# A change to a kernel

A Trainium2 kernel in raw Bass. Each change is traced through the code before it is run; then its result is given, and at the end why.

## The inputs

From the reference program:

~~~python
D_MODEL = 1024
BATCH = 1
SEQ = 512
DEPTH = 2
HEAD_DIM = 64
N_MIXERS = 4
N_HEADS_TOTAL = D_MODEL // HEAD_DIM
G = N_HEADS_TOTAL // N_MIXERS
HW = G * HEAD_DIM
MIX_WIDTH = N_MIXERS * HW
Q_BLOCK = 128
MOBA_BLOCK = 256
MOBA_TOPK = 3
MOBA_QCHUNK = 64
MLA_Q_RANK = D_MODEL // 4
MLA_KV_RANK = D_MODEL // 8
MLA_NOPE_DIM = HEAD_DIM
MLA_ROPE_DIM = HEAD_DIM // 2
MLA_V_DIM = HEAD_DIM
ROPE_THETA = 10000.0
DIL_PAIRS = ((128, 1), (512, 4), (2048, 16))
N_ALIBI_HEADS = 2 * G
D_FF = 256 * (-(-(8 * D_MODEL) // (3 * 256)))
RMS_EPS = 1e-6
NEG_INF = -1e30
MIX_SPLIT_WIDTHS = (HW, HW, HW, HW, HW, HW, G, MLA_Q_RANK, MLA_KV_RANK, MLA_ROPE_DIM, HW, HW, HW)
IN_WIDTH = sum(MIX_SPLIT_WIDTHS)
SPLIT_POINTS = tuple(int(v) for v in np.cumsum(MIX_SPLIT_WIDTHS)[:-1])
kernel_name = 'hymba_style_moba_fox_mla_dilated_macaron'
_drawn_inputs = setup_inputs
def setup_inputs(seed: int = 0) -> dict:
    key = jax.random.key(seed)
    ks = jax.random.split(key, 18)
    f32 = jnp.float32
    L, D = DEPTH, D_MODEL
    def w(k, shape, fan_in):
        return jax.random.normal(k, shape, f32) * fan_in ** -0.5
    def gain(k, shape):
        return 1.0 + 0.1 * jax.random.normal(k, shape, f32)
    return {
        'x': jax.random.normal(ks[0], (BATCH, SEQ, D), f32),
        'norm_ffn1': gain(ks[1], (L, D)),
        'ffn1_gate': w(ks[2], (L, D, D_FF), D),
        'ffn1_up': w(ks[3], (L, D, D_FF), D),
        'ffn1_down': w(ks[4], (L, D_FF, D), D_FF),
        'norm_mix': gain(ks[5], (L, D)),
        'w_in': w(ks[6], (L, D, IN_WIDTH), D),
        'forget_bias': jax.random.uniform(ks[7], (L, G), f32, 1.0, 4.0),
        'mla_q_norm': gain(ks[8], (L, MLA_Q_RANK)),
        'mla_kv_norm': gain(ks[9], (L, MLA_KV_RANK)),
        'w_uq': w(ks[10], (L, MLA_Q_RANK, G * (MLA_NOPE_DIM + MLA_ROPE_DIM)), MLA_Q_RANK),
        'w_ukv': w(ks[11], (L, MLA_KV_RANK, G * (MLA_NOPE_DIM + MLA_V_DIM)), MLA_KV_RANK),
        'w_out': w(ks[12], (L, MIX_WIDTH, D), MIX_WIDTH),
        'norm_ffn2': gain(ks[13], (L, D)),
        'ffn2_gate': w(ks[14], (L, D, D_FF), D),
        'ffn2_up': w(ks[15], (L, D, D_FF), D),
        'ffn2_down': w(ks[16], (L, D_FF, D), D_FF),
        'norm_final': gain(ks[17], (D,)),
    }
def setup_inputs(seed=0):
    import zlib
    import numpy as np
    out = dict(_drawn_inputs(seed))
    spreads = {}
    factors = {'mla_q_norm': 5.824, 'mla_kv_norm': 3.174}
    for name, (base, spread) in spreads.items():
        noise = np.random.default_rng([zlib.crc32(name.encode()), seed]).standard_normal(out[name].shape)
        drawn = base * np.exp(spread * noise) if base else spread * noise
        out[name] = __import__('jax').numpy.asarray(drawn.astype(out[name].dtype))
    for name, factor in factors.items():
        out[name] = (out[name] * factor).astype(out[name].dtype)
    return out
~~~

## The kernel

This version passes the check below. Parts that the changes do not touch are left out, as marked.

~~~python
from contextlib import ExitStack
import numpy as np
import concourse.bass as bass
from concourse import mybir
F32 = mybir.dt.float32
F32R = mybir.dt.float32r
ALU = mybir.AluOpType
ACT = mybir.ActivationFunctionType
P = 128
D = 1024
T = 512
DEPTH = 2
KD = D // P
QT = T // P
HD = 64
G = 4
HW = G * HD
FF = 256 * (-(-(8 * D) // (3 * 256)))
KF = FF // P
Q_RANK, KV_RANK, ROPE = D // 4, D // 8, HD // 2
EPS = 1e-6
# ... lines 22 to 28 stand in the diff
CKV = CQ + Q_RANK
CKR = CKV + KV_RANK
DQ = CKR + ROPE
DK, DV = DQ + HW, DQ + 2 * HW
BLK = 256
GU_STEPS = FF // BLK
DN_K = (8, 8, KF - 16)
DN_PAIRS = D // BLK
DN_STEPS = 3 * DN_PAIRS // 2
FFN_STEPS = GU_STEPS + DN_STEPS
MIX_STEPS = 8
LAYER_STEPS = 2 * FFN_STEPS + MIX_STEPS
MIX0, FFN2 = FFN_STEPS, FFN_STEPS + MIX_STEPS
MIX_HEAD_OUTS = 14
MIX_OUTS = 30
U_FFN1, U_MIX, U_LQ, U_LKV = 0, 1, 2, 3
U_VT = {"C": 4, "A": 6, "B": 10, "D": 14}
U_OT = {"C": 8, "A": 12, "B": 16, "D": 18}
U_FFN2 = 20
LAYER_USES = 21
NORMS = 5
N_FFN1, N_MIX, N_LQ, N_LKV, N_FFN2 = range(NORMS)
LAYER_X = 3 * KD
ORDER = "CABD"
ROWS = {"A": 0, "B": 2, "C": 4, "D": 6}
# ... lines 54 to 64 left out
TRI = [P * i * (i + 1) // 2 for i in range(QT + 1)]
TRT = [0, T, 2 * T, 2 * T - P]
def mix_out(s, p, o=0):
    base = {0: 0, 1: 4}.get(s, 14 + 4 * (s - 2))
# ... lines 69 to 74 stand in the diff
    return [slots[m] for slots, m in ((LATER, n - 1), (SCORED, n)) if m in slots]
def head_out(n):
    return ORDER[n // G], n % G
def raw_dmas(slot, s):
    return s + 1 + (slot == 1) * (s >= MIX0) + (s >= MIX0 + 1)
def build(nc, a, out):
    ctx = ExitStack()
    with ctx:
        def sb(name, shape, dt=F32):
            return ctx.enter_context(nc.sbuf_tensor(name, shape, dt))
        def sem(name):
            return ctx.enter_context(nc.semaphore(name))
        x = sb("x", [P, KD, T])
        xg_hi = sb("xg_hi", [P, KD, T], F32R)
# ... lines 89 to 91 left out
        lo = [sb(f"panel_lo{p}", [P, 8 * P], F32R) for p in range(4)]
        rs = sb("rs", [P, T])
        tmp = [sb(f"tmp{j}", [P, T]) for j in range(2)]
        act = [sb(f"act{j}", [P, T]) for j in range(2)]
        sel = sb("sel", [P, G, P], F32R)
        dec = sb("dec", [P, T], F32R)
        tab = [sb(f"tab{j}", [P, T]) for j in range(2)]
# ... lines 99 to 105 stand in the diff
        fbias = sb("fbias", [P, DEPTH])
        gate = sb("gate", [P, T])
        sel_col = sb("sel_col", [P, G])
        start = -(-nc.sbuf_base // 32) * 32
        sb("region", [P, 2 * KF * T])
        def at(name, offset, shape, dt=F32):
            return nc.alloc_sbuf_tensor_at(name, shape, dt, offset=start + 4 * offset)
        x_rows = at("x_rows", 0, [P, QT, D])
        y_rows = at("y_rows", 0, [P, QT, D])
        gain_rows = at("gain_rows", QT * D, [P, P])
# ... lines 116 to 122 left out
        lat_sq = at("lat_sq", 9 * T, [P, 3, T])
        lat_rs = at("lat_rs", 12 * T, [P, 2, T])
        rot = at("rot", 14 * T, [P, 2, T])
        o1 = 2 * KD * T
        q1 = at("q1", o1, [P, G, T])
        k1 = at("k1", o1 + 4 * T, [P, G, T])
# ... lines 129 to 135 left out
        o_rows = at("o_rows", o2 + 4 * TRI[QT], [P, QT, HW])
        QKV = {"C": (q1, k1, v1), "B": (q1, k1, v1), "A": (q2, k2, v2), "D": (q2, k2, v2)}
        k_misc = at("k_misc", o1 + 14 * T, [P, T])
# ... lines 139 to 147 stand in the diff
        raw_in = [sem(f"raw_in{r}") for r in range(2)]
        hi_ready = sem("hi_ready")
        lo_ready = sem("lo_ready")
# ... lines 151 to 153 left out
        x_ready = sem("x_ready")
        xg_hi_ready = sem("xg_hi_ready")
        xg_lo_ready = sem("xg_lo_ready")
        sq_ready = sem("sq_ready")
        sq_summed = sem("sq_summed")
        small_full = sem("small_full")
        small_free = sem("small_free")
        ln_done = sem("ln_done")
        guess = sem("guess")
        newton = sem("newton")
        rs_ready = sem("rs_ready")
# ... lines 165 to 170 left out
        lat_sq_ready = sem("lat_sq_ready")
        lat_hi_ready = sem("lat_hi_ready")
        lat_lo_ready = sem("lat_lo_ready")
        lat_summed = sem("lat_summed")
# ... lines 175 to 180 stand in the diff
        s_full = sem("s_full")
        logits_ready = sem("logits_ready")
        exp_ready = sem("exp_ready")
# ... lines 184 to 231 left out
        def each_piece(how, dst, src):
            if how[0] == "h":
                return [(dst(how)[:, k], src[:, k]) for k in range(how[1])]
# ... lines 235 to 258 stand in the diff
                    sp.dma_start(d, s).then_inc(raw_in[r], 16)
            def cols(w, l, c, n=BLK):
                tiles = w.shape[1] // P
                at_ = slice(c, c + n) if isinstance(c, int) else bass.ds(c, n)
                return w.rearrange("l (k p) n -> p (l k) n", p=P)[:, bass.ds(l * tiles, tiles), at_]
            def ffn_in(l, s0, name):
                with sp.Fori(0, GU_STEPS) as i:
                    for r, w in enumerate(("gate", "up")):
                        block_in(l, s0 + i, r, [cols(a[f"{name}_{w}"], l, i * BLK)], [rawv(r, KD, 0, BLK)])
                for b in range(3 * DN_PAIRS):
                    pair, third = b // 3, b % 3
                    src = cols(a[f"{name}_down"], l, pair * BLK)[:, 8 * third:8 * third + DN_K[third], :]
# ... lines 271 to 292 left out
            for d in range(KD):
                sp.wait_ge(y_ready, d + 1)
                sp.dma_start(out.rearrange("o (q p) d -> p (o q) d", p=P)[:, :, P * d:P * (d + 1)],
                             y_rows[:, :, P * d:P * (d + 1)]).then_inc(y_out, 16)
# ... lines 297 to 313 stand in the diff
                w_hi, w_lo = pan(hi[p], kp + k, width), pan(lo[p], kp + k, width)
                for j in range(k):
                    for t, (w, v) in enumerate(((w_hi, rhs_hi), (w_hi, rhs_lo), (w_lo, rhs_hi))):
                        mm = pe.matmul(dst, w[:, kp + j, col:col + n], v[:, k0 + j, :],
                                       start=first and j == 0 and t == 0, stop=last and j == k - 1 and t == 2)
                return mm
# ... lines 320 to 328 stand in the diff
                    pe.wait_ge(xg_lo_ready, l * LAYER_X + KD * nth + j + 1)
                    mm = products(dst, p, 1, xg_hi, xg_lo, j == 0, j == KD - 1, k0=j, kp=j)
                return mm
            def ffn(l, s0, nth, use):
                def gate_up(i, first=False):
                    for p in range(4):
# ... lines 335 to 343 left out
                        if first and p == 0:
                            pe.wait_ge(sq_summed, (l * 3 + nth + 1) * (KD - 1))
# ... lines 346 to 349 left out
                for b in range(3 * DN_PAIRS):
# ... lines 351 to 353 left out
                    for h in range(2):
                        p = 2 * (b % 2) + h
                        panel_ready(l, s0 + GU_STEPS + b // 2, p)
                        if third == 0 and pair:
                            pe.wait_ge(x_ready, l * LAYER_X + KD * (nth + 1) + 2 * pair + h - 1)
                        products(bank[4 + h][:], p, DN_K[third], a_hi, a_lo, third == 0, third == 2,
                                 k0=8 * third).then_inc(panel_used, 1)
            def project(l, m, p, ks=range(KD)):
                j = mix_out(m, p)
                b, former = out_bank(j)
                n = 2 * ROPE + G if (m, p) == (0, 3) else P
                if ks[0] == 0:
                    panel_ready(l, MIX0 + m, p)
                    if former >= 0:
                        pe.wait_ge(out_free, l * MIX_OUTS + former + 1)
                mm = products(bank[b][0:n, :], p, len(ks), xg_hi, xg_lo, ks[0] == 0, ks[-1] == KD - 1, n=n,
                              k0=ks[0], kp=ks[0])
                if ks[-1] == KD - 1:
                    mm.then_inc(panel_used, 1)
            def project_out(l, d, ks):
                p = d % 4
                if ks[0] == 0:
                    panel_ready(l, MIX0 + 6 + d // 4, p)
                    if d >= 4:
                        pe.wait_ge(x_ready, l * LAYER_X + 2 * KD + d - 3)
# ... lines 379 to 382 left out
            def up_project(l, p):
# ... lines 384 to 386 left out
                for o in range(4):
                    b, former = out_bank(mix_out(1, p, o))
                    pe.wait_ge(out_free, l * MIX_OUTS + former + 1)
                    mm = products(bank[b][:], p, k, lat_hi, lat_lo, True, True, col=P * o, width=2 * HW, k0=k0)
                    mm.then_inc(panel_used if o == 3 else up_full, 1)
# ... lines 392 to 403 stand in the diff
                q, k, _ = QKV[mixer]
                r0, rows, tile = (0, HD + ROPE, h) if mixer == "C" else (HD * (h % 2), HD, h // 2)
                e = 4 * n + i
# ... lines 407 to 411 left out
                dst = bank[S_BANK[i % 2]][:, 0:w]
# ... lines 413 to 416 left out
            def turn_probs(l, n, kts):
                for kt in kts:
                    for i in range(kt, QT):
                        dst, c = (PT_ODD, TRT[kt] - TRT[1] - P * kt) if kt % 2 else (PT_EVEN, 0)
                        last = pe.transpose(dst[:, c + P * i:c + P * (i + 1)],
                                            prob[n % 2][:, TRI[i] + P * kt:TRI[i] + P * (kt + 1)], ident[:])
                last.then_inc(pt_full, 1)
            def weigh_values(l, n):
# ... lines 425 to 428 left out
                if h == 0:
                    pe.wait_ge(small_free, l * LAYER_USES + U_VT[mixer] + 2)
                if n:
                    pe.wait_ge(o_ready, l * HEADS + n)
                for i in range(QT):
                    for kt in range(i + 1):
                        c = TRT[kt] + P * (i - kt)
                        last = pe.matmul(O_BANK[:, HD * i:HD * (i + 1)], probT[n % 2][:, c:c + P],
                                         v[:, kt, HD * h:HD * (h + 1)], start=kt == 0, stop=kt == i)
                last.then_inc(o_full, 1)
            def turn_values(l, mixer, pair):
# ... lines 440 to 445 left out
                for q in range(QT):
                    last = pe.transpose(SMALL[:, P * q:P * (q + 1)], tmp[pair][:, P * q:P * (q + 1)], ident[:])
                last.then_inc(small_full, 1)
            def turn_outputs(l, mixer, pair, dst=SMALL):
# ... lines 450 to 452 left out
                for q in range(QT):
                    last = pe.transpose(dst[:, P * q:P * (q + 1)],
                                        o_rows[:, q, P * pair:P * (pair + 1)], ident[:])
                last.then_inc(small_full, 1)
# ... lines 457 to 461 left out
            def attend(l, n):
# ... lines 463 to 469 left out
                    turn_probs(l, n - 1, [1, 3])
                if n >= 2:
                    weigh_values(l, n - 2)
# ... lines 473 to 478 stand in the diff
                first_products(l, 1, bank[0][:], 0).then_inc(panel_used, 1)
                pe.wait_ge(sq_summed, (l * 3 + 2) * (KD - 1))
                sum_squares(l, U_MIX, act[0][:])
                for p in (1, 2, 3):
# ... lines 483 to 491 stand in the diff
                project(l, 2, 0)
                for n in range(HEADS):
                    for i in range(QT):
                        if n in SCORED:
                            project(l, *SCORED[n], ks=range(2 * i, 2 * i + 2))
# ... lines 497 to 511 left out
                pe.wait_ge(small_free, l * LAYER_USES + U_OT["D"] + 2)
# ... lines 513 to 517 left out
            pe.wait_ge(sq_summed, (3 * DEPTH + 1) * (KD - 1))
            pe.wait_ge(small_free, DEPTH * LAYER_USES)
            pe.matmul(SMALL[:], ones[:], act[0][:], start=True, stop=True).then_inc(small_full, 1)
            for d in range(KD):
# ... lines 522 to 524 left out
                for q in range(QT):
                    last = pe.transpose(bank[d % 2][:, P * q:P * (q + 1)], tmp[d % 2][:, P * q:P * (q + 1)], ident[:])
                last.then_inc(z_turned, 1)
        @block.scalar
        def _(sc):
            def split_hi(l, s, p, step=None):
                step = s if step is None else step
                sc.wait_ge(panel_used, l * (4 * LAYER_STEPS) + step * 4 + p + 1)
                r = p // 2
                sc.wait_ge(raw_in[r], l * (16 * raw_dmas(r, LAYER_STEPS - 1)) + step * 16
                           + 16 * (raw_dmas(r, s) - s))
                for how, src in pieces(s, p):
                    for d, v in each_piece(how, lambda h_: place(hi[p], h_), src):
                        last = sc.activation(d, v, ACT.Copy)
                last.then_inc(hi_ready, 1)
            def x_tile(m, d, g):
                sc.wait_ge(x_ready, m * KD + d + 1)
                sc.activation(xg_hi[:, d, :], x[:, d, :], ACT.Copy, scale=gain[:, g]).then_inc(xg_hi_ready, 1)
                if d >= 3:
                    sc.wait_ge(sq_summed, m * (KD - 1) + d - 2)
# ... lines 545 to 555 stand in the diff
                        split_hi(l, following, p, step)
                        f = l * (2 * KF) + (KF if s0 else 0) + i * 2 + p % 2 + 1
                        if first and p == 0:
                            norm_guess(l, nrm)
                        if p < 2:
                            sc.wait_ge(gated, f)
                            sc.activation(tmp[p][:], tmp[p][:], ACT.Silu).then_inc(silu_ready, 1)
                        else:
                            sc.wait_ge(a_ready, f)
                            sc.activation(a_hi[:, bass.ds(i * 2 + p - 2, 1), :],
                                          act[p - 2][:].unsqueeze(1), ACT.Copy).then_inc(a_hi_ready, 1)
# ... lines 567 to 570 left out
                for b in range(3 * DN_PAIRS):
                    s = s0 + GU_STEPS + b // 2
                    for h in range(2):
                        if s + 1 < s0 + FFN_STEPS or after:
                            split_hi(l, s + 1, 2 * (b % 2) + h)
                        if b % 3 == 2:
# ... lines 577 to 583 stand in the diff
                    sc.wait_ge(o_full, l * HEADS + n - 1)
                sc.activation(probT[n % 2][:, TRT[1]:TRT[1] + T], PT_ODD[:], ACT.Copy).then_inc(pt_odd, 1)
            def outputs_hi(l, mixer, pair, src=SMALL):
                sc.wait_ge(small_full, l * LAYER_USES + U_OT[mixer] + pair + 1)
                sc.activation(mix_hi[:, ROWS[mixer] + pair, :], src[:], ACT.Copy).then_inc(mix_hi_ready, 1)
            def table_in(which, j):
                sc.dma_start(tab[j][:], a["c_tables"][which]).then_inc(tab_in[j], 16)
# ... lines 591 to 602 stand in the diff
                ffn(l, 0, 0, N_FFN1, True)
                table_in(1, 0)
                table_in(2, 1)
                for p in range(4):
                    split_hi(l, MIX0 + 1, p)
                    if p == 0:
# ... lines 609 to 618 stand in the diff
                for n in range(HEADS + 1):
                    if n < HEADS:
                        for i in range(QT):
                            sc.wait_ge(logits_ready, l * (4 * HEADS) + 4 * n + i + 1)
                            pr = prob[n % 2][:, TRI[i]:TRI[i + 1]]
                            sc.activation(pr, pr, ACT.Exp, scale=-1.0, bias=neg_max[:, n % 2, i:i + 1],
                                          accum_out=row_sum[:, n % 4, i:i + 1]).then_inc(exp_ready, 1)
# ... lines 626 to 634 left out
                    if n == 1:
                        sc.wait_ge(gate_step, l * 9 + 2)
                        g_ = gate[0:G, :]
                        sc.activation(g_, g_, ACT.Exp).then_inc(gate_exp, 1)
                        sc.wait_ge(gate_exp, l * 2 + 1)
                        sc.activation(g_, g_, ACT.Ln, bias=ones[0:G, 0:1]).then_inc(gate_exp, 1)
# ... lines 641 to 651 left out
            for d in range(KD):
                sc.wait_ge(z_turned, d + 1)
                sc.activation(y_rows[:, :, P * d:P * (d + 1)],
                              bank[d % 2][:].rearrange("p (q c) -> p q c", q=QT), ACT.Copy).then_inc(y_ready, 1)
        @block.gpsimd
        def _(po):
            def add_squares(m):
                for d in range(1, KD):
                    po.wait_ge(sq_ready, m * KD + d + 1)
                    if d > 1:
                        po.wait_ge(sq_summed, m * (KD - 1) + d - 1)
                    po.tensor_tensor(act[0][:], act[0][:], tmp[d % 2][:], ALU.add).then_inc(sq_summed, 1)
            def ffn(l, second, nth, nrm):
                with po.Fori(0, GU_STEPS) as i:
                    for j in range(2):
                        po.wait_ge(rs_ready, l * NORMS + nrm + 1)
                        po.wait_ge(silu_ready, l * (2 * KF) + (KF if second else 0) + i * 2 + j + 1)
                        po.tensor_tensor(tmp[j][:], tmp[j][:], rs[:], ALU.mult).then_inc(silu_scaled, 1)
                add_squares(l * 3 + nth + 1)
            add_squares(0)
            with po.Fori(0, DEPTH) as l:
                ffn(l, False, 0, N_FFN1)
                po.wait_ge(lat_sq_ready, l * 3 + 2)
                po.tensor_tensor(lat_sq[:, 0, :], lat_sq[:, 0, :], lat_sq[:, 1, :], ALU.add).then_inc(lat_summed, 1)
                for j in range(2):
                    po.wait_ge(out_free, l * MIX_OUTS + mix_out(1, 2, 2 + j) + 1)
                    po.wait_ge(tab_in[j], l * 80 + 16)
                    po.tensor_tensor(rot[:, j, :], rot[:, j, :], tab[j][:], ALU.mult).then_inc(rope_mul, 1)
# ... lines 680 to 682 left out
        def _(dv):
            def split_lo(l, s, p, step=None):
                step = s if step is None else step
                dv.wait_ge(hi_ready, l * (4 * LAYER_STEPS) + step * 4 + p + 1)
                for how, src in pieces(s, p):
                    for (d, v), (h_, _) in zip(each_piece(how, lambda q: place(lo[p], q), src),
                                               each_piece(how, lambda q: place(hi[p], q), src)):
                        last = dv.tensor_tensor(d, v, h_.bitcast(F32), ALU.subtract)
                last.then_inc(lo_ready, 1)
            def x_lo(nth, d, g):
                dv.wait_ge(xg_hi_ready, nth + 1)
                dv.scalar_tensor_tensor(xg_lo[:, d, :], x[:, d, :], gain[:, g], xg_hi[:, d, :].bitcast(F32),
                                        ALU.mult, ALU.subtract).then_inc(xg_lo_ready, 1)
            def x_tile(l, src, nth, d, g, half):
                dv.scalar_tensor_tensor(x[:, d, :], src[:], half, x[:, d, :], ALU.mult, ALU.add
# ... lines 698 to 716 stand in the diff
                def gate_up(i, following, step, first=False):
                    for p in range(4):
                        if first and p == 0:
                            norm(l, nrm, D, rs[:])
                        j, f = p % 2, l * (2 * KF) + (KF if s0 else 0) + i * 2 + p % 2 + 1
                        panel_done(l, s0 + i, p)
                        if p < 2:
                            dv.tensor_tensor(tmp[j][:], bank[p][:], rs[:], ALU.mult).then_inc(gated, 1)
                        else:
                            dv.wait_ge(silu_scaled, f)
                            dv.tensor_tensor(act[j][:], bank[p][:], tmp[j][:], ALU.mult).then_inc(a_ready, 1)
                        split_lo(l, following, p, step)
                        if p >= 2:
                            dv.wait_ge(a_hi_ready, f)
                            dv.tensor_tensor(a_lo[:, bass.ds(i * 2 + j, 1), :], act[j][:].unsqueeze(1),
                                             a_hi[:, bass.ds(i * 2 + j, 1), :].bitcast(F32),
                                             ALU.subtract).then_inc(a_lo_ready, 1)
# ... lines 734 to 747 left out
            def emptied(l, o, dst, src, by):
                dv.tensor_tensor(dst, src, by, ALU.mult).then_inc(out_free, 1)
            def values_turned(l, mixer, pair):
                dv.wait_ge(small_full, l * LAYER_USES + U_VT[mixer] + pair + 1)
                dv.tensor_copy(QKV[mixer][2][:, :, P * pair:P * (pair + 1)],
                               SMALL[:].rearrange("p (q c) -> p q c", q=QT)).then_inc(small_free, 1)
            def outputs_lo(l, mixer, pair, src=SMALL):
                dv.wait_ge(mix_hi_ready, l * KD + 2 * ORDER.index(mixer) + pair + 1)
                row = ROWS[mixer] + pair
                dv.tensor_tensor(mix_lo[:, row, :], src[:], mix_hi[:, row, :].bitcast(F32), ALU.subtract
                                 ).then_inc(small_free, 1)
# ... lines 759 to 763 left out
            def latents_and_rotary_key(l):
                for p in range(4):
                    if p == 0:
                        norm(l, N_MIX, D, rs[:])
                    panel_done(l, MIX0, p)
                    if p < 3:
# ... lines 770 to 776 stand in the diff
                    else:
                        n = 2 * ROPE + G
                        emptied(l, p, k_misc[0:n, :], bank[p][0:n, :], rs[0:n, :])
                        split_lo(l, MIX0 + 1, p)
                        dv.wait_ge(out_free, l * MIX_OUTS + p + 1)
                        for j in range(2):
                            dv.wait_ge(tab_in[j], l * 80 + 16)
                        dv.tensor_tensor(k_rot[0:ROPE, :], k_misc[0:ROPE, :], tab[0][0:ROPE, :], ALU.mult
                                         ).then_inc(rope_in, 1)
# ... lines 786 to 794 stand in the diff
                    for o in range(4):
                        j = mix_out(1, p, o)
                        src = bank[out_bank(j)[0]]
# ... lines 798 to 810 left out
                for h in range(G):
                    r = slice(ROPE * h, ROPE * (h + 1))
                    dv.tensor_tensor(q1[HD:HD + ROPE, h, :], rot[r, 0, :], rot[r, 1, :], ALU.add).then_inc(rope_done, 1)
            def project(l, m, p):
                panel_done(l, MIX0 + m, p)
                name = DEST[m, p]
# ... lines 817 to 844 stand in the diff
                if mixer in "AD":
                    table = tab[n % 2]
                dv.wait_ge(s_full, 4 * n + i + 1)
                w = P * (i + 1)
                dv.tensor_tensor_reduce(prob[n % 2][:, TRI[i]:TRI[i + 1]], bank[S_BANK[i % 2]][:, 0:w],
                                        table[:, T - w:T], -scale, BIG, ALU.add, ALU.min,
# ... lines 851 to 857 left out
            def outputs(l, n):
                _, h = head_out(n)
                dv.wait_ge(o_full, l * HEADS + n + 1)
                dv.reciprocal(inv_sum[:, n % 2, :], row_sum[:, n % 4, :]).then_inc(inv_ready, 1)
                dv.wait_ge(inv_ready, l * HEADS + n + 1)
                dv.tensor_tensor(o_rows[:, :, HD * h:HD * (h + 1)],
                                 O_BANK[:, 0:QT * HD].rearrange("p (q c) -> p q c", q=QT),
                                 inv_sum[:, n % 2, :].unsqueeze(2).to_broadcast([P, QT, HD]),
                                 ALU.mult).then_inc(o_ready, 1)
            dv.memset(ones[:], 1.0).then_inc(setup_done, 1)
            dv.memset(dec[:].bitcast(F32), 0.0).then_inc(setup_done, 1)
# ... lines 869 to 896 stand in the diff
                for n in range(HEADS + 1):
                    if n < HEADS:
                        for i in range(QT):
                            if i == QT - 1 and n in SCORED:
                                project(l, *SCORED[n])
# ... lines 902 to 907 left out
                    if n + 1 < HEADS and ORDER[(n + 1) // G] in "AD":
                        mixer, h = head_out(n + 1)
                        earlier = 1 + h // 2 + (2 if mixer == "D" else 0)
                        dv.wait_ge(tab_in[(n + 1) % 2], l * 80 + 16 * (earlier + 1))
                    if n:
# ... lines 913 to 922 stand in the diff
                outputs(l, HEADS - 1)
                outputs_lo(l, "D", 0)
                outputs_lo(l, "D", 1, bank[2])
                dv.sem_clear(s_full)
                for m in (6, 7):
                    for p in range(4):
                        panel_done(l, MIX0 + m, p)
                        d = 4 * (m - 6) + p
                        x_tile(l, bank[WO_BANK[p]], l * LAYER_X + 2 * KD + d, d, gain_at(l, 2, d), 1.0)
                        split_lo(l, MIX0 + m + 1, p)
                ffn(l, FFN2, 2, N_FFN2, False)
            norm(DEPTH, N_FFN1, D, rs[:])
# ... lines 935 to 941 stand in the diff
    t = np.arange(P)[:, None] + (T - P)
    dist = (t - np.arange(T)[None, :]).astype(np.int64)
    ok = dist >= 0
    f = np.float32
    out = [np.where(ok, 0.0, NEG)]
    inv = f(10000.0) ** (-np.arange(0, ROPE, 2, dtype=f) / f(ROPE))
# ... lines 948 to 961 left out
def kernel(**inputs):
# ... lines 963 to 965 left out
    sel_col = np.zeros((P, G), np.float32)
# ... lines 967 to 975 left out
~~~

## The check

Each version is built for the chip and then run in the instruction-level simulator with its race detector on. The run must end, and the outputs must be finite and agree with the reference within bounds. A version can fail by a data race, a semaphore race, a deadlock, NaN or inf, wrong values, a read of memory that it has not written, or a refusal by the build. The simulator fills memory that was never written with NaN and refuses most reads of bytes that still belong to an earlier tile.

## Change 1, to the kernel above

~~~diff
--- before.py
+++ after.py
@@ -22,7 +22,13 @@
 NEG = -1e30
 BIG = 3e38
 SCALE = HD ** -0.5
+EXP_LN = "natural_log_exp_and_others"
 SCALE_MLA = (HD + ROPE) ** -0.5
+GAINS = {"norm_ffn1": 0, "norm_final": DEPTH * KD, "norm_mix": (DEPTH + 1) * KD, "norm_ffn2": (2 * DEPTH + 1) * KD,
+         "mla_q_norm": (3 * DEPTH + 1) * KD, "mla_kv_norm": (3 * DEPTH + 1) * KD + DEPTH * Q_RANK // P}
+GAIN_ROWS = GAINS["mla_kv_norm"] + DEPTH
+X_PARTS = 2
+X_BANKS = (2, 3, 4, 5, 6)
 AQ, AK, AV, BQ, BK, BV = (HW * i for i in range(6))
 BF = 6 * HW
 CQ = BF + G
@@ -69,6 +75,9 @@
     if s == 1:
         return base + {0: 0, 1: 1, 2: 2, 3: 6}[p] + o
     return base + p
+def gain_col(l, g, d):
+    l, name = (l + 1, "norm_ffn1") if g == 3 else (l, ("norm_ffn1", "norm_mix", "norm_ffn2")[g])
+    return bass.ds(l * KD + (GAINS[name] + d), 1)
 def out_bank(j):
     return (j % 4, j - 4) if j < MIX_HEAD_OUTS else (j % 2, j - 2)
 def freed_panels(n):
@@ -99,7 +108,7 @@
         causal = sb("causal", [P, T])
         ident = sb("ident", [P, P])
         ones = sb("ones", [P, P])
-        gain = sb("gain", [P, 62])
+        gain = sb("gain", [P, GAIN_ROWS])
         neg_max = sb("neg_max", [P, 2, QT])
         row_sum = sb("row_sum", [P, 4, QT])
         inv_sum = sb("inv_sum", [P, 2, QT])
@@ -139,9 +148,15 @@
         k_rot = at("k_rot", o1 + 15 * T, [P, T])
         bank = [ctx.enter_context(nc.psum_tensor(f"bank{b}", [P, T], F32)) for b in range(8)]
         S_BANK, PT_EVEN, PT_ODD, O_BANK, SMALL = (2, 3), bank[4], bank[5], bank[6], bank[7]
+        LKV_BANK = bank[4]
         WO_BANK = (0, 1, 3, 4)
+        LAT_V = (tmp[0][:], lat_sq[:, 1, :])
+        LAT_GUESS = (tmp[1][:], lat_sq[:, 2, :])
+        gate_z = rot[0:G, 0, :]
+        gains_in = sem("gains_in")
+        gain_ready = sem("gain_ready")
         consts_in = sem("consts_in")
-        x_in = sem("x_in")
+        x_in = [sem(f"x_in{h}") for h in range(X_PARTS)]
         setup_done = sem("setup_done")
         gain_full = sem("gain_full")
         turned = sem("turned")
@@ -175,6 +190,7 @@
         rope_in = sem("rope_in")
         rope_mul = sem("rope_mul")
         rope_done = sem("rope_done")
+        rope_keys = sem("rope_keys")
         tab_in = [sem(f"tab_in{j}") for j in range(2)]
         gate_step = sem("gate_step")
         gate_exp = sem("gate_exp")
@@ -235,24 +251,16 @@
             return [(dst(how), src)]
         @block.sync
         def _(sp):
-            sp.dma_start(x_rows[:], a["x"].rearrange("o (q p) d -> p (o q) d", p=P)).then_inc(x_in, 16)
-            n_rows = 0
-            for l in range(DEPTH):
-                for g in ("norm_ffn1", "norm_mix", "norm_ffn2"):
-                    sp.dma_start(gain_rows[n_rows:n_rows + KD, :],
-                                 a[g][l].rearrange("(k p) -> k p", p=P)).then_inc(consts_in, 16)
-                    n_rows += KD
-            sp.dma_start(gain_rows[n_rows:n_rows + KD, :],
-                         a["norm_final"].rearrange("(k p) -> k p", p=P)).then_inc(consts_in, 16)
-            sp.dma_start(gain_rows[56:60, :],
-                         a["mla_q_norm"].rearrange("l (k p) -> (l k) p", p=P)).then_inc(consts_in, 16)
-            sp.dma_start(gain_rows[60:62, :], a["mla_kv_norm"]).then_inc(consts_in, 16)
-            sp.dma_start(ident[:], a["c_ident"]).then_inc(consts_in, 16)
-            sp.dma_start(sel_col[:], a["c_sel"]).then_inc(consts_in, 16)
-            sp.dma_start(causal[:], a["c_tables"][0]).then_inc(consts_in, 16)
-            with nc.allow_non_contiguous_dma(reason="eight numbers"):
-                sp.dma_start(fbias[2 * ROPE:2 * ROPE + G, :],
-                             a["forget_bias"].rearrange("l g -> g l")).then_inc(consts_in, 16)
+            for h in range(X_PARTS):
+                c = slice(h * D // X_PARTS, (h + 1) * D // X_PARTS)
+                sp.dma_start(x_rows[:, :, c], a["x"].rearrange("o (q p) d -> p (o q) d", p=P)[:, :, c]
+                             ).then_inc(x_in[h], 16)
+                if h == 0:
+                    sp.dma_start(ident[:], a["c_ident"]).then_inc(gains_in, 16)
+                    for g, row in GAINS.items():
+                        src = a[g].rearrange("(k p) -> k p", p=P) if g == "norm_final" else \
+                            a[g].rearrange("l (k p) -> (l k) p", p=P)
+                        sp.dma_start(gain_rows[row:row + src.shape[0], :], src).then_inc(gains_in, 16)
             def block_in(l, step, r, src, dst):
                 sp.wait_ge(lo_ready, l * (4 * LAYER_STEPS) + step * 4 + 2 * r + 2)
                 for d, s in zip(dst, src):
@@ -297,17 +305,18 @@
             sp.wait_ge(y_out, 16 * KD)
         @block.tensor
         def _(pe):
-            pe.wait_ge(consts_in, 16 * 13)
-            pe.transpose(SMALL[:, 0:62], gain_rows[0:62, :], ident[0:62, 0:62]).then_inc(gain_full, 1)
-            pe.wait_ge(x_in, 16)
+            pe.wait_ge(gains_in, 16 * (1 + len(GAINS)))
+            pe.transpose(SMALL[:, 0:GAIN_ROWS], gain_rows[0:GAIN_ROWS, :], ident[0:GAIN_ROWS, 0:GAIN_ROWS]
+                         ).then_inc(gain_full, 1)
             for d in range(KD):
-                if d >= 2:
-                    pe.wait_ge(x_ready, d - 1)
+                if d % (KD // X_PARTS) == 0:
+                    pe.wait_ge(x_in[d // (KD // X_PARTS)], 16)
+                if d >= len(X_BANKS):
+                    pe.wait_ge(x_ready, d - len(X_BANKS) + 1)
                 for q in range(QT):
-                    last = pe.transpose(bank[d % 2][:, P * q:P * (q + 1)],
+                    last = pe.transpose(bank[X_BANKS[d % len(X_BANKS)]][:, P * q:P * (q + 1)],
                                         x_rows[:, q, P * d:P * (d + 1)], ident[:])
                 last.then_inc(turned, 1)
-            pe.wait_ge(setup_done, 9)
             def panel_ready(l, step, p):
                 pe.wait_ge(lo_ready, l * (4 * LAYER_STEPS) + step * 4 + p + 5)
             def products(dst, p, k, rhs_hi, rhs_lo, first, last, col=0, n=P, width=P, k0=0, kp=0):
@@ -320,9 +329,10 @@
             def small_use(l, u):
                 if u:
                     pe.wait_ge(small_free, l * LAYER_USES + u)
-            def sum_squares(l, u, src):
-                small_use(l, u)
-                pe.matmul(SMALL[:], ones[:], src, start=True, stop=True).then_inc(small_full, 1)
+            def sum_squares(l, u, src, dst=SMALL):
+                if dst is SMALL:
+                    small_use(l, u)
+                pe.matmul(dst[:], ones[:], src, start=True, stop=True).then_inc(small_full, 1)
             def first_products(l, nth, dst, p):
                 pe.wait_ge(x_ready, l * LAYER_X + KD * nth + KD - 1)
                 for j in range(KD):
@@ -392,12 +402,14 @@
             def queries_ready(l, n):
                 mixer, h = head_out(n)
                 if mixer == "C":
-                    pe.wait_ge(rope_done, l * 8 + 8)
+                    pe.wait_ge(rope_keys, l + 1)
+                    pe.wait_ge(rope_done, l * 5 + 5)
                     pe.wait_ge(out_free, l * MIX_OUTS + mix_out(1, 3, 1) + 1)
                 else:
                     keys = next(sp_ for sp_, d in DEST.items() if d == f"k{mixer}{h // 2}")
                     pe.wait_ge(out_free, l * MIX_OUTS + mix_out(*keys) + 1)
                 if n == 2 * G:
+                    pe.wait_ge(setup_done, 8)
                     pe.wait_ge(gate_step, l * 9 + 9)
             def scores(l, n, i):
                 mixer, h = head_out(n)
@@ -473,6 +485,7 @@
                 if 1 <= n <= HEADS:
                     pe.wait_ge(pt_even, l * (2 * HEADS) + 2 * (n - 1) + 1)
                     turn_probs(l, n - 1, [2])
+            pe.wait_ge(setup_done, 1)
             with pe.Fori(0, DEPTH) as l:
                 ffn(l, 0, 0, U_FFN1)
                 panel_ready(l, MIX0, 0)
@@ -483,9 +496,9 @@
                     project(l, 0, p)
                 pe.wait_ge(lat_summed, l + 1)
                 sum_squares(l, U_LQ, lat_sq[:, 0, :])
+                pe.wait_ge(lat_sq_ready, l * 3 + 3)
+                sum_squares(l, U_LKV, lat_sq[:, 2, :], LKV_BANK)
                 project(l, 1, 0)
-                pe.wait_ge(lat_sq_ready, l * 3 + 3)
-                sum_squares(l, U_LKV, lat_sq[:, 2, :])
                 project(l, 1, 1)
                 up_project(l, 2)
                 up_project(l, 3)
@@ -545,11 +558,20 @@
                 sc.activation((tmp[d % 2] if d else act[0])[:], x[:, d, :], ACT.Square).then_inc(sq_ready, 1)
             def norm_guess(l, n):
                 c = l * NORMS + n
-                use = (U_FFN1, U_MIX, U_LQ, U_LKV, U_FFN2)[n]
+                use = {N_FFN1: U_FFN1, N_MIX: U_MIX, N_FFN2: U_FFN2}[n]
+                sc.preload_act_table_set(EXP_LN)
                 sc.wait_ge(small_free, l * LAYER_USES + use + 1)
                 sc.activation(tmp[1][:], tmp[0][:], ACT.Ln).then_inc(ln_done, 1)
                 sc.wait_ge(ln_done, c + 1)
                 sc.activation(tmp[1][:], tmp[1][:], ACT.Exp, scale=-0.5).then_inc(guess, 1)
+            def latent_guesses(l):
+                for j in range(2):
+                    v, g = LAT_V[j], LAT_GUESS[j]
+                    sc.wait_ge(small_free, l * LAYER_USES + (U_LQ, U_LKV)[j] + 1)
+                    sc.activation(g[:], v[:], ACT.Ln).then_inc(ln_done, 1)
+                for j in range(2):
+                    sc.wait_ge(ln_done, l * NORMS + (N_LQ, N_LKV)[j] + 1)
+                    sc.activation(LAT_GUESS[j][:], LAT_GUESS[j][:], ACT.Exp, scale=-0.5).then_inc(guess, 1)
             def ffn(l, s0, nth, nrm, after):
                 def gate_up(i, following, step, first=False):
                     for p in range(4):
@@ -577,7 +599,7 @@
                             d = 2 * (b // 3) + h
                             x_tile(l * 3 + nth + 1, d, gain_at(l, nth + 1, d))
             def gain_at(l, g, d):
-                return bass.ds(l * (3 * KD) + g * KD + d, 1)
+                return gain_col(l, g, d)
             def copy_pt(l, n):
                 sc.wait_ge(pt_full, l * (3 * HEADS) + 3 * n + 2)
                 if n >= 2:
@@ -591,12 +613,17 @@
             def latent(l, j):
                 sc.wait_ge(out_free, l * MIX_OUTS + j + 1)
                 sc.activation(lat_sq[:, j, :], lat[:, j, :], ACT.Square).then_inc(lat_sq_ready, 1)
-                g = l * 2 + 56 + j if j < 2 else l + 60
+                g = l * 2 + (GAINS["mla_q_norm"] + j) if j < 2 else l + GAINS["mla_kv_norm"]
                 sc.activation(lat_hi[:, j, :], lat[:, j, :], ACT.Copy,
                               scale=gain[:, bass.ds(g, 1)]).then_inc(lat_hi_ready, 1)
-            sc.wait_ge(setup_done, 9)
+            sc.wait_ge(gain_ready, 1)
             for d in range(KD):
                 x_tile(0, d, slice(d, d + 1))
+            sc.dma_start(causal[:], a["c_tables"][0]).then_inc(consts_in, 16)
+            sc.dma_start(sel_col[:], a["c_sel"]).then_inc(consts_in, 16)
+            with nc.allow_non_contiguous_dma(reason="eight numbers"):
+                sc.dma_start(fbias[2 * ROPE:2 * ROPE + G, :],
+                             a["forget_bias"].rearrange("l g -> g l")).then_inc(consts_in, 16)
             with sc.Fori(0, DEPTH) as l:
                 for p in range(4):
                     split_hi(l, 0, p)
@@ -609,10 +636,13 @@
                         norm_guess(l, N_MIX)
                     if p < 3:
                         latent(l, p)
+                sc.wait_ge(rope_done, l * 5 + 1)
+                sc.activation(k1[HD:HD + ROPE, 1:G, :],
+                              k1[HD:HD + ROPE, 0:1, :].to_broadcast([ROPE, G - 1, T]), ACT.Copy
+                              ).then_inc(rope_keys, 1)
+                latent_guesses(l)
                 split_hi(l, MIX0 + 2, 0)
-                norm_guess(l, N_LQ)
                 split_hi(l, MIX0 + 2, 1)
-                norm_guess(l, N_LKV)
                 split_hi(l, MIX0 + 2, 2)
                 split_hi(l, MIX0 + 2, 3)
                 split_hi(l, MIX0 + 3, 0)
@@ -698,19 +728,23 @@
                                         ).then_inc(x_ready, 1)
                 x_lo(nth, d, g)
             def gain_at(l, g, d):
-                return bass.ds(l * (3 * KD) + g * KD + d, 1)
-            def norm(l, n, width, dst):
-                c = l * NORMS + n
+                return gain_col(l, g, d)
+            def mean_square(l, n, width, src, v):
                 use = (U_FFN1, U_MIX, U_LQ, U_LKV, U_FFN2)[n]
                 dv.wait_ge(small_full, l * LAYER_USES + use + 1)
-                dv.tensor_scalar(tmp[0][:], SMALL[:], 1.0 / width, EPS, ALU.mult, ALU.add).then_inc(small_free, 1)
+                dv.tensor_scalar(v, src[:], 1.0 / width, EPS, ALU.mult, ALU.add).then_inc(small_free, 1)
+            def refine(l, n, v, r, dst):
+                c = l * NORMS + n
                 dv.wait_ge(guess, c + 1)
-                dv.tensor_tensor(act[1][:], tmp[1][:], tmp[1][:], ALU.mult).then_inc(newton, 1)
+                dv.tensor_tensor(act[1][:], r, r, ALU.mult).then_inc(newton, 1)
                 dv.wait_ge(newton, c * 2 + 1)
-                dv.scalar_tensor_tensor(act[1][:], act[1][:], -0.5, tmp[0][:], ALU.mult, ALU.mult).then_inc(newton, 1)
+                dv.scalar_tensor_tensor(act[1][:], act[1][:], -0.5, v, ALU.mult, ALU.mult).then_inc(newton, 1)
                 dv.wait_ge(newton, c * 2 + 2)
-                dv.scalar_tensor_tensor(dst, act[1][:], 1.5, tmp[1][:], ALU.add, ALU.mult).then_inc(rs_ready, 1)
+                dv.scalar_tensor_tensor(dst, act[1][:], 1.5, r, ALU.add, ALU.mult).then_inc(rs_ready, 1)
                 dv.wait_ge(rs_ready, c + 1)
+            def norm(l, n, width, dst):
+                mean_square(l, n, width, SMALL, tmp[0][:])
+                refine(l, n, tmp[0][:], tmp[1][:], dst)
             def panel_done(l, step, p):
                 dv.wait_ge(panel_used, l * (4 * LAYER_STEPS) + step * 4 + p + 5)
             def ffn(l, s0, nth, nrm, after):
@@ -770,7 +804,7 @@
                         emptied(l, p, lat[:, p, :], bank[p][:], rs[:])
                         split_lo(l, MIX0 + 1, p)
                         dv.wait_ge(lat_hi_ready, l * 3 + p + 1)
-                        g = l * 2 + 56 + p if p < 2 else l + 60
+                        g = l * 2 + (GAINS["mla_q_norm"] + p) if p < 2 else l + GAINS["mla_kv_norm"]
                         dv.scalar_tensor_tensor(lat_lo[:, p, :], lat[:, p, :], gain[:, bass.ds(g, 1)],
                                                 lat_hi[:, p, :].bitcast(F32), ALU.mult, ALU.subtract
                                                 ).then_inc(lat_lo_ready, 1)
@@ -786,9 +820,8 @@
                         dv.tensor_tensor(gate[0:ROPE, :], k_misc[ROPE:2 * ROPE, :], tab[1][ROPE:2 * ROPE, :], ALU.mult
                                          ).then_inc(rope_in, 1)
                         dv.wait_ge(rope_in, l * 2 + 2)
-                        for h in range(G):
-                            dv.tensor_tensor(k1[HD:HD + ROPE, h, :], k_rot[0:ROPE, :], gate[0:ROPE, :], ALU.add
-                                             ).then_inc(rope_done, 1)
+                        dv.tensor_tensor(k1[HD:HD + ROPE, 0, :], k_rot[0:ROPE, :], gate[0:ROPE, :], ALU.add
+                                         ).then_inc(rope_done, 1)
             def up_projections(l):
                 for p in (2, 3):
                     by, dst = lat_rs[:, p - 2, :], (q1, k1)[p - 2]
@@ -817,28 +850,33 @@
                 pair, (q, k, _) = int(name[2]), QKV[name[1]]
                 dst = {"q": q, "k": k}[name[0]][:, pair, :] if name[0] != "v" else tmp[pair][:]
                 emptied(l, mix_out(m, p), dst, bank[out_bank(mix_out(m, p))[0]][:], rs[:])
-            def gates_in(l):
-                dv.tensor_scalar(k_rot[0:G, :], k_misc[2 * ROPE:2 * ROPE + G, :],
-                                 fbias[2 * ROPE:2 * ROPE + G, bass.ds(l, 1)], None, ALU.add).then_inc(gate_step, 1)
-                dv.wait_ge(gate_step, l * 9 + 1)
-                dv.scalar_tensor_tensor(gate[0:G, :], k_rot[0:G, :], -1.0, k_rot[0:G, :], ALU.mult, ALU.min
-                                        ).then_inc(gate_step, 1)
-            def gates_out(l):
-                dv.wait_ge(gate_exp, l * 2 + 2)
-                dv.scalar_tensor_tensor(k_rot[0:G, :], k_rot[0:G, :], 0.0, gate[0:G, :], ALU.min, ALU.subtract
-                                        ).then_inc(gate_step, 1)
-                dv.wait_ge(gate_step, l * 9 + 3)
-                dv.tensor_tensor_scan(gate[0:G, :], ones[0:G, 0:1].to_broadcast([G, T]), k_rot[0:G, :], 0.0,
-                                      ALU.mult, ALU.add).then_inc(gate_step, 1)
-                dv.wait_ge(gate_step, l * 9 + 4)
-                dv.tensor_scalar(k_rot[0:G, :], gate[0:G, :], -1.0 / SCALE, None, ALU.mult).then_inc(gate_step, 1)
-                dv.wait_ge(gate_step, l * 9 + 5)
-                dv.tensor_copy(dec[0:G, :], k_rot[0:G, :]).then_inc(gate_step, 1)
-                dv.tensor_copy(dec[64:64 + G, :], k_rot[0:G, :]).then_inc(gate_step, 1)
-                dv.wait_ge(gate_step, l * 9 + 6)
-                for r in (32, 96):
-                    dv.tensor_tensor(dec[r:r + G, :], k_rot[0:G, :], dec[0:G, :].bitcast(F32), ALU.subtract
+            def gates(l, n):
+                z, g_ = gate_z, gate[0:G, :]
+                if n == 1:
+                    dv.tensor_scalar(z, k_misc[2 * ROPE:2 * ROPE + G, :],
+                                     fbias[2 * ROPE:2 * ROPE + G, bass.ds(l, 1)], None, ALU.add
                                      ).then_inc(gate_step, 1)
+                    dv.wait_ge(gate_step, l * 9 + 1)
+                    dv.scalar_tensor_tensor(g_, z, -1.0, z, ALU.mult, ALU.min).then_inc(gate_step, 1)
+                elif n == 2:
+                    dv.wait_ge(gate_exp, l * 2 + 2)
+                    dv.scalar_tensor_tensor(z, z, 0.0, g_, ALU.min, ALU.subtract).then_inc(gate_step, 1)
+                elif n == 3:
+                    dv.wait_ge(gate_step, l * 9 + 3)
+                    dv.tensor_tensor_scan(g_, ones[0:G, 0:1].to_broadcast([G, T]), z, 0.0, ALU.mult, ALU.add
+                                          ).then_inc(gate_step, 1)
+                elif n == 4:
+                    dv.wait_ge(gate_step, l * 9 + 4)
+                    dv.tensor_scalar(z, g_, -1.0 / SCALE, None, ALU.mult).then_inc(gate_step, 1)
+                elif n == 5:
+                    dv.wait_ge(gate_step, l * 9 + 5)
+                    dv.tensor_copy(dec[0:G, :], z).then_inc(gate_step, 1)
+                    dv.tensor_copy(dec[64:64 + G, :], z).then_inc(gate_step, 1)
+                elif n == 6:
+                    dv.wait_ge(gate_step, l * 9 + 6)
+                    for r in (32, 96):
+                        dv.tensor_tensor(dec[r:r + G, :], z, dec[0:G, :].bitcast(F32), ALU.subtract
+                                         ).then_inc(gate_step, 1)
             def logits(l, n, i):
                 mixer, h = head_out(n)
                 table, scale = causal, SCALE_MLA if mixer == "C" else SCALE
@@ -869,28 +907,35 @@
             dv.memset(sel[:].bitcast(F32), 0.0).then_inc(setup_done, 1)
             dv.memset(inv_sum[:], 0.0).then_inc(panel_used, 4)
             dv.memset(neg_max[:], 0.0).then_inc(lo_ready, 4)
-            dv.wait_ge(consts_in, 16 * 13)
-            dv.wait_ge(setup_done, 3)
+            dv.memset(row_sum[:], 0.0).then_inc(setup_done, 1)
+            dv.wait_ge(gain_full, 1)
+            dv.tensor_copy(gain[:], SMALL[:, 0:GAIN_ROWS]).then_inc(gain_ready, 1)
+            dv.wait_ge(gain_ready, 1)
+            for d in range(KD + 1):
+                if d < KD:
+                    dv.wait_ge(turned, d + 1)
+                    dv.tensor_copy(x[:, d, :], bank[X_BANKS[d % len(X_BANKS)]][:]).then_inc(x_ready, 1)
+                if d:
+                    dv.wait_ge(x_ready, d)
+                    x_lo(d - 1, d - 1, slice(d - 1, d))
+            dv.wait_ge(consts_in, 16 * 3)
+            dv.wait_ge(setup_done, 4)
             for r in range(0, P, 32):
                 dv.tensor_copy(sel[r:r + G, :, :], sel_col[r:r + G, :].unsqueeze(2).to_broadcast([G, G, P])
                                ).then_inc(setup_done, 1)
-            dv.memset(row_sum[:], 0.0).then_inc(setup_done, 1)
-            dv.wait_ge(gain_full, 1)
-            dv.tensor_copy(gain[:], SMALL[:, 0:62]).then_inc(setup_done, 1)
-            dv.wait_ge(setup_done, 9)
-            for d in range(KD):
-                dv.wait_ge(turned, d + 1)
-                dv.tensor_copy(x[:, d, :], bank[d % 2][:]).then_inc(x_ready, 1)
-                x_lo(d, d, slice(d, d + 1))
             with dv.Fori(0, DEPTH) as l:
                 for p in range(4):
                     split_lo(l, 0, p)
                 ffn(l, 0, 0, N_FFN1, True)
                 latents_and_rotary_key(l)
-                for p, (n, rank) in enumerate(((N_LQ, Q_RANK), (N_LKV, KV_RANK))):
-                    norm(l, n, rank, lat_rs[:, p, :])
-                    project(l, 1, p)
-                    split_lo(l, MIX0 + 2, p)
+                mean_square(l, N_LQ, Q_RANK, SMALL, LAT_V[0])
+                mean_square(l, N_LKV, KV_RANK, LKV_BANK, LAT_V[1])
+                project(l, 1, 0)
+                for j, n in enumerate((N_LQ, N_LKV)):
+                    refine(l, n, LAT_V[j], LAT_GUESS[j], lat_rs[:, j, :])
+                split_lo(l, MIX0 + 2, 0)
+                project(l, 1, 1)
+                split_lo(l, MIX0 + 2, 1)
                 up_projections(l)
                 project(l, 2, 0)
                 split_lo(l, MIX0 + 3, 0)
@@ -913,10 +958,7 @@
                         copy_pt(l, n - 1, 2)
                     for m, p in freed_panels(n):
                         split_lo(l, MIX0 + m + 1, p)
-                    if n == 1:
-                        gates_in(l)
-                    if n == 2:
-                        gates_out(l)
+                    gates(l, n)
                     turned_in_slot(l, n, 1)
                     if n in LATER:
                         project(l, *LATER[n])
@@ -935,7 +977,7 @@
             for d in range(KD):
                 if d >= 2:
                     dv.wait_ge(z_turned, d - 1)
-                g = 3 * DEPTH * KD + d
+                g = GAINS["norm_final"] + d
                 dv.scalar_tensor_tensor(tmp[d % 2][:], x[:, d, :], gain[:, g:g + 1], rs[:], ALU.mult, ALU.mult
                                         ).then_inc(z_ready, 1)
 def tables():
~~~

### Trace

**Step 1. The hunks in order.**
- Constants: `EXP_LN`, `GAINS`, `GAIN_ROWS`, `X_PARTS = 2`, `X_BANKS = (2,3,4,5,6)`. New `gain_col`.
- Names: `gain` has `GAIN_ROWS` columns. New `LKV_BANK = bank[4]`, `LAT_V`, `LAT_GUESS`, `gate_z = rot[0:G, 0, :]`; new semaphores `gains_in`, `gain_ready`, two `x_in`, `rope_keys`.
- Sync: x in two column halves; ident and six gain loads on `gains_in`. The other three constants move to ScalarE's queue on `consts_in`.
- TensorE: five startup banks, `setup_done` waits 1 and 8, LKV sum into bank 4 ahead of `project(l, 1, 0)`, `rope_done` target `l*5+5` plus `rope_keys`.
- ScalarE: waits `gain_ready`, preloads a table set, broadcasts rotary keys into `k1`, runs `latent_guesses`.
- VectorE: `norm` split into `mean_square` and `refine`, one rotary key write, gates spread over n = 1..6 in `gate_z`, startup reordered.

**Step 2. Do the gain rows line up?** `norm_ffn1` has rows 0..15, `norm_final` 16..23, `norm_mix` 24..39, `norm_ffn2` 40..55, `mla_q_norm` 56..59, `mla_kv_norm` 60..61. `GAIN_ROWS` is 60+2 = 62, so `gain` keeps its size. `gain_col(l, 3, d)` gives (l+1)*8+d: 8..15 for l=0, the second layer's ffn1 gain, and 16..23 for l=1, the final gain. `gain_col(1, 2, 7)` is 8+40+7 = 55. The latent indices are 56+2l+j and 60+l. Every column holds the gain its reader wants.

**Step 3. Startup loads.** ident plus six gains make seven DMAs; `gains_in` is awaited at 16*7, the full total. Each x half has its own semaphore, awaited at 16 at d=0 and d=4. `consts_in` gets three increments of 16 and VectorE awaits 48. Only full totals are awaited.

**Step 4. Startup banks.** Tiles 0..4 go to banks 2..6; d=5 reuses bank 2 after `x_ready >= 1`, d=6 bank 3 after 2, d=7 bank 4 after 3. Can the first FFN write a bank VectorE still reads? `first_products` waits `x_ready >= 7`, so tiles 5 and 6 in banks 2 and 3 are out. Tile 7 is in bank 4, and completing the first panel needs `xg_lo_ready` at 8, issued after tile 7's copy and a wait on it. The down projection reaches banks 4 and 5 only afterwards.

**Step 5. SMALL at the start.** `gain` is copied out of bank 7 and the first `sum_squares` with u=0 has no `small_free` wait. TensorE first waits `sq_summed >= 7`; those sums need ScalarE squares, and ScalarE starts after `gain_ready >= 1`, raised by that copy. The bank reuse is ordered.

**Step 6. setup_done.** Increments: ones 1, dec 2, sel 3, row_sum 4, four sel copies 5..8. VectorE waits 4 before the sel copies. TensorE's wait for 1 covers `ones`; its wait for 8 at n == 8 covers `sel` and `dec`. ScalarE no longer waits for `setup_done`: is its `accum_out` write ordered after the `row_sum` memset? It waits `logits_ready`, raised by VectorE after `dv.wait_ge(setup_done, 4)`, so it follows the memset. The Ln bias on `ones` is reached through `gate_step`, likewise later. `causal` and `fbias` are read by VectorE behind the 48 wait.

**Step 7. Startup x loop.** At d=1 VectorE copies tile 1, waits `x_ready >= 1`, then `x_lo(0)` waits `xg_hi_ready >= 1`. At d=8 only `x_lo(7)` runs, waiting 8 on both. ScalarE needs only `x_ready` d+1 and the `sq_summed` chain on GpSimd. There is no cycle.

**Step 8. LKV in bank 4.** The last user is the FFN down projection; `sum_squares(U_MIX)` waited for all squares of the new x, so VectorE has read bank 4. The next printed writer is `turn_probs` into `PT_EVEN`, which depends on probabilities made after `mean_square(N_LKV)`. `small_full` reaches 3 then 4 with l=0, both from TensorE; VectorE awaits 3 then 4. The next SMALL writer waits `small_free` 4, after both reads.

**Step 9. Latent scratch.** `lat_sq[:,1]` is overwritten with v after `small_full` 4; TensorE had waited `lat_summed`, so GpSimd's read of it is done. `lat_sq[:,2]` is overwritten by ScalarE after `small_free` 4, which follows the matmul reading it. `tmp[1]` is rewritten after `small_free` 3, and VectorE finished the mix refinement with a `rs_ready` wait before that. Does `project(l, 1, 0)`, now between v and its refinement, write `tmp[0]`? `DEST` is left out. The passing order normalised LKV through `tmp[0]` and `tmp[1]` directly after this projection, before any value turn (use 3 before 4), so a value held there would have been lost; this slot is a query or key.

**Step 10. Counts of the split norm.** `ln_done` becomes 3, 4 and each Exp waits for its own; `guess` becomes 3, 4, matching `c + 1` for c = 2, 3. Newton waits are 5, 6 and 7, 8. Each dependent step on one engine has a wait, needed because the skill's VectorE page says its drain does not make read-after-write safe. `norm_guess` is left only with keys its dictionary has.

**Step 11. Cycle around the latents?** ScalarE waits `rope_done >= 1`; VectorE reaches it after `split_lo(MIX0+1, 3)`, whose `split_hi` ScalarE already issued. ScalarE then awaits `small_free` 4, needing TensorE's LKV sum, needing `latent(2)`, already issued. VectorE takes both mean squares before awaiting any guess. `project(l, 1, 0)` follows on TensorE and frees `split_hi(MIX0+2, 0)`. The chain moves forward only.

**Step 12. Rotary keys.** `rope_done` is now 1+4 = 5 a layer, matching `l*5+5` and ScalarE's `l*5+1`. The ScalarE copy reads partitions 64..95 of head 0 and writes heads 1..3 there, three rows of 512 against a broadcast source, SBUF both sides. The printed writers of those partitions are this pair; C scores wait `rope_keys >= l+1`. Later B writes to `k1` follow C scores through `s_full`. Whether a left-out line awaits `rope_done` by its old count cannot be seen.

**Step 13. Gates.** `rot` lies at 14T..16T, just under `o1` = 16T. The left-out definitions prevent certainty, but `mix_hi` and `mix_lo` of 8T each would fill 0..16T, with D rows 6 and 7 of `mix_lo` on `rot`; those are written near n = 14 or later, while z is last read at n = 6. `gate_step` runs 1,2 | 3 | 4 | 5 | 6,7 | 8,9, and the waits 1, 3, 4, 5, 6 match. ScalarE's Exp and Ln at n=1 await 2, and VectorE awaits `gate_exp` 2 at n=2. Head 8 needs 9, raised at n=6. Two-input operations start all SBUF inputs on partition 0, one quadrant; the writes to 32, 64 and 96 only move the output.

**Step 14. Table preload.** `preload_act_table_set(EXP_LN)` names a set the skill's ScalarE page lists as holding exp and ln. The Trainium skill does not say how the builder takes this call; it touches no kernel data, and Silu follows as an ordinary activation.

**Step 15. Weighing.** No printed line gives a fault. The riskiest new access is `gate_z` held in `rot` across six heads, closed by TensorE's wait for `gate_step` 9 at head 8 and VectorE's `s_full` waits from that head on, ahead of D's `outputs_lo`; next is bank 4 for LKV, closed by the `sq_summed` wait before and the `small_free` chain after. Residual doubt lies in the left-out region map and the preload call. The forecast is a pass.

Verdict before the run: it passes the check (chance of passing: 86 in 100).

### Result

The version passed the check.

## Why change 1 passed

A near version failed with a semaphore race:

~~~text
SemaphoreRace: PE (I-462) waits for semaphore $103 x_in >= 16, which can be met by SP (I-78) (incremented it to 16) and also by SP (I-79) (incremented it to 32): on hardware the wait may pass after either.
~~~

From that version to this one (the hunks that bear on the fault; 2 others are left out):

~~~diff
--- before.py
+++ after.py
@@ -157,5 +157,5 @@
         gain_ready = sem("gain_ready")
         consts_in = sem("consts_in")
-        x_in = sem("x_in")
+        x_in = [sem(f"x_in{h}") for h in range(X_PARTS)]
         setup_done = sem("setup_done")
         gain_full = sem("gain_full")
@@ -253,7 +253,13 @@
         def _(sp):
             for h in range(X_PARTS):
-                sp.dma_start(x_rows[:, :, h * D // X_PARTS:(h + 1) * D // X_PARTS],
-                             a["x"].rearrange("o (q p) d -> p (o q) d", p=P)[:, :, h * D // X_PARTS:(h + 1) * D // X_PARTS]
-                             ).then_inc(x_in, 16)
+                c = slice(h * D // X_PARTS, (h + 1) * D // X_PARTS)
+                sp.dma_start(x_rows[:, :, c], a["x"].rearrange("o (q p) d -> p (o q) d", p=P)[:, :, c]
+                             ).then_inc(x_in[h], 16)
+                if h == 0:
+                    sp.dma_start(ident[:], a["c_ident"]).then_inc(gains_in, 16)
+                    for g, row in GAINS.items():
+                        src = a[g].rearrange("(k p) -> k p", p=P) if g == "norm_final" else \
+                            a[g].rearrange("l (k p) -> (l k) p", p=P)
+                        sp.dma_start(gain_rows[row:row + src.shape[0], :], src).then_inc(gains_in, 16)
             def block_in(l, step, r, src, dst):
                 sp.wait_ge(lo_ready, l * (4 * LAYER_STEPS) + step * 4 + 2 * r + 2)
@@ -305,8 +311,7 @@
             for d in range(KD):
                 if d % (KD // X_PARTS) == 0:
-                    pe.wait_ge(x_in, 16 * (d // (KD // X_PARTS) + 1))
+                    pe.wait_ge(x_in[d // (KD // X_PARTS)], 16)
                 if d >= len(X_BANKS):
                     pe.wait_ge(x_ready, d - len(X_BANKS) + 1)
-                    pe.wait_ge(sq_ready, d - len(X_BANKS) + 1)
                 for q in range(QT):
                     last = pe.transpose(bank[X_BANKS[d % len(X_BANKS)]][:, P * q:P * (q + 1)],
~~~

The easiest place to break was the split load of x. The change turns one DMA into two column halves, and TensorE must know which half has landed. The line that keeps it right is `x_in = [sem(f"x_in{h}") for h in range(X_PARTS)]`, with each half incrementing `x_in[h]` and TensorE waiting `pe.wait_ge(x_in[d // (KD // X_PARTS)], 16)` at d=0 and d=4. Each semaphore has one DMA of 16, so only that half can meet its wait.

The near version put both halves on one `x_in` and waited 16, then 32. Its message names that: PE (I-462) waits for `x_in >= 16`, which SP (I-78) or SP (I-79) can meet. The rule is in the message and in the skill's DMA page: a DMA's engines finish independently and two DMAs in flight on one semaphore can fill each other's count, so 16 does not show that the first half has landed. The first transpose could then read `x_rows` columns not yet written.

The seven loads sharing `gains_in` are safe because the only wait is for the full total, 16*7; `consts_in` likewise is awaited only at 48.

The trace in hindsight. The forecast was right. Step 3 decided it: one semaphore per half, awaited at 16, and full totals of 112 and 48 elsewhere. Step 9 inferred the target of `project(l, 1, 0)` from the old order because `DEST` is left out; step 13 guessed that `mix_lo` lies on `rot`; step 12 left open an unseen wait on `rope_done`; step 14 left open the preload call. The pass settles these for the build and simulator, not for the chip. Step 15 ranked `gate_z` and bank 4 as riskiest, while the near version broke at the x semaphore that step 3 had closed.

To carry over. When one DMA is split into parts that a consumer awaits separately, check that each part has its own semaphore; a shared one is sound only when every increment that a wait does not count is ordered after that wait or after the increments that it counts.
